# A change to a kernel

A Trainium2 kernel in Tile for eight cores. Each change is traced through the code before it is run; then its result is given, and at the end why.

## The inputs

From the reference program:

~~~python
D_MODEL = 1024
BATCH = 1
SEQ = 512
DEPTH = 1
HEAD_DIM = 64
A_HEADS = 4
A_VDIM = 2 * HEAD_DIM
B_HEADS = 8
B_KV_HEADS = 2
B_GROUP = B_HEADS // B_KV_HEADS
A_OUT = A_HEADS * A_VDIM
B_OUT = B_HEADS * HEAD_DIM
D_MIX = A_OUT + B_OUT
A_QK = A_HEADS * 2 * HEAD_DIM
B_Q = B_HEADS * HEAD_DIM
B_KV = B_KV_HEADS * HEAD_DIM
SPLITS = (A_QK, A_QK, A_OUT, B_Q, B_KV, B_KV)
D_IN_PROJ = sum(SPLITS)
Q_BLOCK = 128
GRID_W = 64
ROPE_THETA = 10000.0
EPS = 1e-6
N_EXPERTS = 32
TOP_K = 4
D_EXPERT = 1024
SWIGLU_LIMIT = 7.0
SWIGLU_ALPHA = 1.702
MOE_BLOCK = 256
kernel_name = "hymba_diffattn_axialgqa_moe_encoder"
_drawn_inputs = setup_float32
def setup_float32(seed: int = 0) -> dict:
    key = jax.random.key(0)
    ks = jax.random.split(key, 24)
    f = jnp.float32
    def nrm(k, shape, scale):
        return jax.random.normal(k, shape, f) * scale
    def gain(k, shape):
        return 1.0 + 0.02 * jax.random.normal(k, shape, f)
    L = DEPTH
    return {
        "x": jax.random.normal(ks[0], (BATCH, SEQ, D_MODEL), f),
        "norm1_g": gain(ks[1], (L, D_MODEL)),
        "w_in": nrm(ks[2], (L, D_MODEL, D_IN_PROJ), D_MODEL ** -0.5),
        "a_qnorm_g": gain(ks[3], (L, HEAD_DIM)),
        "a_knorm_g": gain(ks[4], (L, HEAD_DIM)),
        "a_lq1": nrm(ks[5], (L, HEAD_DIM), 0.1),
        "a_lk1": nrm(ks[6], (L, HEAD_DIM), 0.1),
        "a_lq2": nrm(ks[7], (L, HEAD_DIM), 0.1),
        "a_lk2": nrm(ks[8], (L, HEAD_DIM), 0.1),
        "a_subln_g": gain(ks[9], (L, A_VDIM)),
        "b_qnorm_g": gain(ks[10], (L, HEAD_DIM)),
        "b_knorm_g": gain(ks[11], (L, HEAD_DIM)),
        "w_out": nrm(ks[12], (L, D_MIX, D_MODEL), D_MIX ** -0.5),
        "norm2_g": gain(ks[13], (L, D_MODEL)),
        "router_w": nrm(ks[14], (L, D_MODEL, N_EXPERTS), D_MODEL ** -0.5),
        "router_b": nrm(ks[15], (L, N_EXPERTS), 0.01),
        "w_gate": nrm(ks[16], (L, N_EXPERTS, D_MODEL, D_EXPERT), D_MODEL ** -0.5),
        "b_gate": nrm(ks[17], (L, N_EXPERTS, D_EXPERT), 0.01),
        "w_up": nrm(ks[18], (L, N_EXPERTS, D_MODEL, D_EXPERT), D_MODEL ** -0.5),
        "b_up": nrm(ks[19], (L, N_EXPERTS, D_EXPERT), 0.01),
        "w_down": nrm(ks[20], (L, N_EXPERTS, D_EXPERT, D_MODEL), D_EXPERT ** -0.5),
        "b_down": nrm(ks[21], (L, N_EXPERTS, D_MODEL), 0.01),
    }
def setup_float32(seed=0):
    import zlib
    import numpy as np
    out = dict(_drawn_inputs(seed))
    spreads = {}
    factors = {'a_lq1': 98.944,
     'b_qnorm_g': 8.0,
     'b_knorm_g': 6.511,
     'b_gate': 8.0,
     'b_up': 23.065,
     'b_down': 8.0,
     'a_knorm_g': 3.071,
     'router_b': 2.729}
    for name, (base, spread) in spreads.items():
        noise = np.random.default_rng([zlib.crc32(name.encode()), seed]).standard_normal(out[name].shape)
        drawn = base * np.exp(spread * noise) if base else spread * noise
        out[name] = __import__('jax').numpy.asarray(drawn.astype(out[name].dtype))
    for name, factor in factors.items():
        out[name] = (out[name] * factor).astype(out[name].dtype)
    return out
def setup_inputs():
    return {k: jnp.asarray(v).astype(jnp.bfloat16) for k, v in setup_float32(0).items()}
~~~

## The kernel

This version passes the check below. Parts that the changes do not touch are left out, as marked.

~~~python
import math
import numpy as np
import concourse.bass as bass
import concourse.tile as tile
from concourse import mybir
F32 = mybir.dt.float32
I32 = mybir.dt.int32
F16 = mybir.dt.float16
BF16 = mybir.dt.bfloat16
ALU = mybir.AluOpType
ACTF = mybir.ActivationFunctionType
AX = mybir.AxisListType
E = mybir.EngineType
GROUPS = [list(range(8))]
CAP = 112
PACK = 256
NW = 16
EPS = 1e-6
DEPTH = 4
def input_shard_spec():
    ax = ("core_a", "core_b", "hbm")
    return {
        "w_gate": (None, ax, None, None),
        "w_up": (None, ax, None, None),
        "w_down": (None, ax, None, None),
        "b_gate": (None, ax, None),
        "b_up": (None, ax, None),
    }
def _tables():
# ... lines 30 to 33 left out
    blk = (p[:, None] // 16 == np.arange(8)[None, :]).astype(np.float32)
    c16 = np.concatenate([ident, upper, iota, blk], axis=1).astype(np.float16)
    pos = (4 * p[:, None] + np.arange(4)[None, :]).astype(np.float32)
    f1 = (10000.0 ** (-(np.arange(0, 64, 2, dtype=np.float32) / 64))).astype(np.float32)
# ... lines 38 to 47 left out
def kernel(tc, ins, outs):
    nc = tc.nc
    V, A, T, G, SP = nc.vector, nc.scalar, nc.tensor, nc.gpsimd, nc.sync
# ... lines 51 to 57 left out
    with (
        tc.sbuf_pool(name="w", bufs=NW) as wp,
        tc.sbuf_pool(name="const", bufs=1) as cp,
        tc.manual_schedule(engines={E.PE, E.Activation, E.DVE, E.SP, E.Pool}),
    ):
        pp_cm = tc.psum_pool(name="ps", bufs=8)
        psum = {"pool": pp_cm.__enter__()}
        def bank(dt=F32, n=None):
            n = n or (512 if dt == F32 else 1024)
            return psum["pool"].tile([128, n], dt, tag="bank", name="bank")
        c16 = cp.tile([128, 264 + CAP], F16, name="c16")
        id16, upper = c16[:, 0:128], c16[:, 128:256]
        ones_ = cp.tile([128, 128], F16, name="ones_")
        ones16 = ones_[:]
        iota1 = c16[:, 256 : 256 + CAP]
        c32 = cp.tile([128, 256], F32, name="c32")
        id32, fold = c32[:, 0:128], c32[:, 128:256]
        rowp = cp.tile([74, 128], BF16, name="rowp")
        colp = cp.tile([128, 74], F32, name="colp")
        rw = cp.tile([128, 4, 32], BF16, name="rw")
        rw32 = cp.tile([128, 4, 32], F32, name="rw32")
        rb = cp.tile([128, 32], BF16, name="rb")
        xr = cp.tile([128, 512], BF16, name="xr")
        bd = cp.tile([32, 1024], BF16, name="bd")
        lq = cp.tile([128, 4, 64], BF16, name="lq")
        sel = cp.tile([128, 256], F16, name="sel")
        wz = cp.tile([128, 512], F16, name="wz")
        G.memset(wz[:], 0.0)
        id16b = cp.tile([128, 128], BF16, name="id16b")
        xb = cp.tile([128, 512], F32, name="xb")
        g_all = cp.tile([128, 4, 32], F16, name="g_all")
        h2_all = cp.tile([128, 4, 2, 512], BF16, name="h2_all")
        order = []
        for what, e in (("gu", 0), ("gu", 1), ("d", 0), ("gu", 2), ("d", 1), ("d", 2), ("gu", 3), ("d", 3)):
            for b in range(2):
                if what == "gu":
                    order += [(n, e, b, (slice(2 * p, 2 * p + 2), slice(0, 512))) for n in ("w_gate", "w_up") for p in range(4)]
                else:
                    for c in range(2):
                        order += [("w_down", e, b, (slice(4 * p, 4 * p + 4), slice(256 * c, 256 * c + 256))) for p in range(2)]
        chunk = {}
        issued = []
        def after(d, i):
            tc.add_manual_dep(
                d.ins, i.ins.name, mybir.DependencyInfo(mybir.DependencyClass.Sync, mybir.DependencyReason.DATA), reason="pace",
            )
        def stream(n, gate=None):
            for _ in range(min(n, len(order) - len(issued))):
                name, e, half, (ks, ns) = order[len(issued)]
                if (name, e, half) not in chunk:
                    chunk[name, e, half] = wp.tile([128, 8, 512], BF16, tag="w", name="wchunk")
                t = chunk[name, e, half]
                src = ins[name][0, e].rearrange("(k p) n -> p k n", p=128)[:, :, half * 512 : half * 512 + 512]
                d = SP.dma_start(out=t[:, ks, ns], in_=src[:, ks, ns])
                if len(issued) >= DEPTH:
                    after(d, issued[-DEPTH])
                if gate is not None:
                    after(d, gate)
                    gate = None
                issued.append(d)
        tick = cp.tile([1, 8], F32, name="tick")
        def sent(i):
            return G.memset(tick[:, i : i + 1], 0.0)
        def warm(n):
            w = bank()
            for _ in range(n):
                T.matmul(w[:], lhsT=id16, rhs=wz[:], start=True, stop=True)
        A.preload_act_table_set("natural_log_exp_and_others")
        if True:
            ap_cm = tc.sbuf_pool(name="attn", bufs=1)
            ap_ = ap_cm.__enter__()
            x_sb = wp.tile([128, 4, 1024], BF16, tag="w", name="x_sb")
            w_sb = wp.tile([128, 8, 448], BF16, tag="w", name="w_sb")
            wout = wp.tile([128, 8, 512], BF16, tag="w", name="wout")
            rope = ap_.tile([128, 2, 4, 2, 32], F32, name="rope")
            gain = ap_.tile([128, 4, 64], BF16, name="gain")
            g1row = ap_.tile([8, 128], BF16, name="g1row")
# ... lines 135 to 152 left out
            G.dma_start(out=rope[:], in_=rope_d[:].rearrange("p (a t v f) -> p a t v f", a=2, t=4, v=2))
            for i, n in enumerate(("a_knorm_g", "b_knorm_g", "a_qnorm_g", "b_qnorm_g")):
                G.dma_start(out=gain[:, i, :], in_=ins[n][0].partition_broadcast(128))
            wov = ins["w_out"][0].rearrange("(k p) n -> p k n", p=128)
# ... lines 157 to 163 left out
            ]
            small += [(lq[:, i, :], ins[n][0].partition_broadcast(128)) for i, n in enumerate(("a_lq1", "a_lq2", "a_lk1", "a_lk2"))]
            small += [(rw[:], ins["router_w"][0][bass.ds(half_d * 512, 512), :].rearrange("(k p) n -> p k n", p=128))]
            small += [(rb[:], ins["router_b"][0].partition_broadcast(128)), (bd[:], ins["b_down"][0]), (sel[:], sel_d[:])]
            for i, (dst, src) in enumerate(small):
                SP.dma_start(out=dst, in_=src)
                if i % 2:
                    stream(1)
            stream(13)
            gq = ap_.tile([128, 4, 64], F32, name="gq")
            gs_ = ap_.tile([128, 4, 64], F32, name="gs_")
            T1 = ap_.tile([128, 2, 4, 2, 64], F32, name="T1")
            T2 = ap_.tile([128, 2, 4, 2, 64], F32, name="T2")
# ... lines 177 to 181 left out
                for v in range(2):
                    for dst, gg, cs in ((T1, gq, 0), (T2, gs_, 1)):
                        G.tensor_tensor(
                            out=dst[:, i, :, v, :].rearrange("p t (h f) -> p t h f", h=2),
                            in0=gg[:, 2 * i + v, :].rearrange("p (h f) -> p h f", h=2).unsqueeze(1).to_broadcast([128, 4, 2, 32]),
                            in1=rope[:, cs, :, v, :].unsqueeze(2).to_broadcast([128, 4, 2, 32]),
                            op=ALU.mult,
                        )
            G.memset(ones_[:], 1.0)
            G.tensor_copy(out=xr[:], in_=x_sb[:].rearrange("p t d -> p (t d)")[:, bass.ds(pid * 512, 512)])
            G.tensor_copy(out=id32, in_=id16)
            for h in range(2):
                G.tensor_tensor(out=fold[:, 64 * h : 64 * h + 64], in0=id16[:, 0:64], in1=id16[:, 64:128], op=ALU.add)
            w16 = ap_.tile([128, 8, 448], F16, name="w16")
            g1big = ap_.tile([128, 8, 128], BF16, name="g1big")
            qkT = ap_.tile([128, 2, 512], F16, name="qkT")
            va = ap_.tile([128, 4, 192], F16, name="va")
            xT = ap_.tile([128, 8, 512], BF16, name="xT")
            junk = ap_.tile([128, 1024], BF16, name="junk")
            ss1 = ap_.tile([128, 4], F32, name="ss1")
            rx = ap_.tile([128, 4], F32, name="rx")
            epsb = ap_.tile([128, 4], F32, name="epsb")
            V.tensor_copy(out=id16b[:], in_=id16)
            pcol = bank(BF16)
            T.transpose(pcol[:, 0:8], g1row[:], id16b[0:8, 0:8])
            A.copy(g1big[:], pcol[:, 0:8].unsqueeze(2).to_broadcast([128, 8, 128]))
            for t in range(4):
                pt = bank(BF16)
                for k in range(8):
                    T.transpose(pt[:, k * 128 : k * 128 + 128], x_sb[:, t, k * 128 : k * 128 + 128], id16b[:])
# ... lines 212 to 225 left out
            def qk_proj(i):
                ws = slice(128 * i, 128 * i + 128)
                pq = bank()
                for t in range(4):
                    for k in range(8):
                        T.matmul(pq[:, t * 128 : t * 128 + 128], lhsT=xT[:, k, t * 128 : t * 128 + 128], rhs=w16[:, k, ws], start=k == 0, stop=k == 7)
                qk[i] = pq
            def v_proj(t0):
                pv = bank()
                for t in (t0, t0 + 1):
                    for k in range(8):
                        T.matmul(pv[:, (t - t0) * 192 : (t - t0) * 192 + 192], lhsT=xT[:, k, t * 128 : t * 128 + 128], rhs=w16[:, k, 256:448], start=k == 0, stop=k == 7)
                return pv
            def v_out(t0, pv):
                for t in (t0, t0 + 1):
                    A.activation(va[:, t, :], pv[:, (t - t0) * 192 : (t - t0) * 192 + 192], ACTF.Copy, scale=rx[:, t : t + 1])
            def rotate(i):
                pq = qk[i]
                sq = rp.tile([128, 512], F32, name="sq")
                A.activation(sq[:], pq[:], ACTF.Square)
                a = rp.tile([128, 512], F32, name="ra")
                b = rp.tile([128, 512], F32, name="rb_")
# ... lines 248 to 254 left out
                s = rp.tile([128, 8], F32, name="s8")
                V.reduce_sum(out=s[:], in_=sq[:].rearrange("p (v f) -> p v f", v=8), axis=AX.X)
                V.scalar_tensor_tensor(
                    out=s[:].rearrange("p (t v) -> p t v", v=2), in0=s[:].rearrange("p (t v) -> p t v", v=2), scalar=1.0 / 64,
# ... lines 259 to 263 left out
            def finish_qk(i):
                qk16 = rp.tile([128, 4, 128], F16, name="qk16")
                V.tensor_tensor(
                    out=qk16[:].rearrange("p t (v f) -> p (t v) f", v=2),
                    in0=ra[i][:].rearrange("p (v f) -> p v f", v=8),
                    in1=s8[i][:].unsqueeze(2).to_broadcast([128, 8, 64]),
                    op=ALU.mult,
                )
                pt = bank(F16)
                for t in range(4):
                    T.transpose(pt[:, t * 128 : t * 128 + 128], qk16[:, t, :], id16)
                A.copy(qkT[:, i, :], pt[:, 0:512])
            qk_proj(0)
            qk_proj(1)
            pv0 = v_proj(0)
            warm(10)
            rotate(0)
            rotate(1)
# ... lines 282 to 285 left out
            finish_qk(1)
            warm(4)
            rp_cm.__exit__(None, None, None)
            lg_all = cp.tile([128, 4, 2, 33], F32, name="lg_all")
            o_send = cp.tile([128, 4, 2, 192], F16, name="o_send")
            o_recv = cp.tile([128, 8, 192], F16, name="o_recv")
            cc_cm = tc.collective(replica_groups=GROUPS, shared_outs=[o_recv[:], h2_all[:], lg_all[:]], sems=4)
            cc = cc_cm.__enter__()
            def send(cc, i, dst, src, **pattern):
                inc = cc.remote_dma_broadcast_einops(dst, src, remote_sem=cc.sems[i], **pattern)
                cc.wait_inc(cc.sems[i], inc, acquire=[dst])
            units = [(t, br) for t in range(4) for br in range(2)]
            with tc.sbuf_pool(name="sm", bufs=4) as sp_:
                Ps, dens, PTs = {}, {}, {}
                for i in range(len(units) + 3):
                    if i < 8:
                        t, br = units[i]
                        b0 = br * 64
                        s_ps = bank()
                        T.matmul(s_ps[:], lhsT=qkT[b0 : b0 + 64, 1, t * 128 : t * 128 + 128], rhs=qkT[b0 : b0 + 64, 0, :], start=True, stop=True)
                        nm = sp_.tile([128, 1], F32, name="nm")
                        V.tensor_reduce(out=nm[:], in_=s_ps[:], axis=AX.X, op=ALU.max, negate=True)
                        P = sp_.tile([128, 512], F16, name="P")
                        den = sp_.tile([128, 1], F32, name="den")
                        A.activation(P[:], s_ps[:], ACTF.Exp, bias=nm[:], accum_out=den[:])
                        Ps[i], dens[i] = P, den
                    if 0 <= i - 2 < 8:
                        j = i - 2
                        pt = bank(F16)
                        for kt in range(4):
                            T.transpose(pt[:, kt * 128 : kt * 128 + 128], Ps[j][:, kt * 128 : kt * 128 + 128], id16)
                        PT = sp_.tile([128, 512], F16, name="PT")
                        V.tensor_copy(out=PT[:], in_=pt[:, 0:512])
                        V.reciprocal(out=dens[j][:], in_=dens[j][:])
                        PTs[j] = PT
                    if 0 <= i - 3 < 8:
                        j = i - 3
                        t, br = units[j]
                        c0, cn = (0, 128) if br == 0 else (128, 64)
                        o_ps = bank()
                        for kt in range(4):
                            T.matmul(o_ps[:, 0:cn], lhsT=PTs[j][:, kt * 128 : kt * 128 + 128], rhs=va[:, kt, c0 : c0 + cn], start=kt == 0, stop=kt == 3)
                        A.activation(o_send[:, t, :, c0 : c0 + cn], o_ps[:, 0:cn].unsqueeze(1).to_broadcast([128, 2, cn]), ACTF.Copy, scale=dens[j][:])
            send(cc, 0, o_recv[:], o_send[:].rearrange("p t h f -> p (t h) f"), rearrange="R p S f -> S p R f")
            stream(11, sent(0))
            ap_cm.__exit__(None, None, None)
            bp_cm = tc.sbuf_pool(name="rows", bufs=1, reuse_waits="tile")
            ap_ = bp_cm.__enter__()
            pcol = bank(BF16)
            T.transpose(pcol[:, 0:73], rowp[0:73, :], id16b[0:73, 0:73])
            A.copy(colp[:, 0:73], pcol[:, 0:73])
            V.tensor_scalar(out=colp[:, 32:64], in0=colp[:, 32:64], scalar1=1.0, scalar2=None, op0=ALU.add)
            subg = colp[:, 72:73]
            lp = cp.tile([128, 2, 64], F32, name="lp")
            ls = cp.tile([128, 2], F32, name="ls")
            neglam = cp.tile([128, 1], F32, name="neglam")
            V.tensor_tensor(out=lp[:], in0=lq[:, 0:2, :], in1=lq[:, 2:4, :], op=ALU.mult)
            V.reduce_sum(out=ls[:], in_=lp[:], axis=AX.X)
            A.activation(ls[:], ls[:], ACTF.Exp)
            V.tensor_sub(out=neglam[:], in0=ls[:, 1:2], in1=ls[:, 0:1])
            V.tensor_scalar(out=neglam[:], in0=neglam[:], scalar1=-0.2, scalar2=None, op0=ALU.add)
            V.tensor_tensor(out=rw32[:], in0=rw[:], in1=colp[:, bass.ds(64 + half_d * 4, 4)].unsqueeze(2).to_broadcast([128, 4, 32]), op=ALU.mult)
            warm(12)
            junk = ap_.tile([128, 512], BF16, name="junk2")
            od = ap_.tile([128, 4, 128], F32, name="od")
            oc = ap_.tile([128, 4, 128], F16, name="oc")
            sso = ap_.tile([128, 4], F32, name="sso")
            orv = o_recv[:].rearrange("p (h c) f -> p h c f", c=2)
            V.scalar_tensor_tensor(out=od[:], in0=orv[:, :, 1, 0:128], scalar=neglam[:], in1=orv[:, :, 0, 0:128], op0=ALU.mult, op1=ALU.add)
            ob = ap_.tile([128, 8, 64], F16, name="ob")
            A.copy(ob[:], o_recv[:, :, 128:192])
            for j in range(2):
                A.activation(junk[:, j * 128 : j * 128 + 128], od[:, j, :], ACTF.Square, accum_out=sso[:, j : j + 1])
# ... lines 359 to 361 left out
            oT = ap_.tile([128, 8, 128], F16, name="oT")
            ptt = bank(F16)
            for j in range(4):
                T.transpose(ptt[:, j * 128 : 128 + j * 128], ob[:, 2 * j : 2 * j + 2, :].rearrange("p a f -> p (a f)"), id16)
            V.tensor_copy(out=oT[:, 4:8, :], in_=ptt[:, 0:512].rearrange("p (j n) -> p j n", j=4))
            V.tensor_tensor(out=oc[:], in0=od[:], in1=sso[:].unsqueeze(2).to_broadcast([128, 4, 128]), op=ALU.mult)
            y_ps = bank()
            def out_proj(j, first, last):
                T.matmul(y_ps[:], lhsT=oT[:, j, :], rhs=wout[:, j, :], start=first, stop=last)
            for j in range(4, 8):
                out_proj(j, j == 4, False)
            ptt = bank(F16)
            for j in range(4):
                T.transpose(ptt[:, j * 128 : j * 128 + 128], oc[:, j, :], id16)
            V.tensor_scalar(out=oT[:, 0:4, :], in0=ptt[:, 0:512].rearrange("p (j n) -> p j n", j=4), scalar1=subg, scalar2=None, op0=ALU.mult)
            for j in range(4):
                out_proj(j, False, j == 3)
            x1 = ap_.tile([128, 512], F32, name="x1")
            x1b = ap_.tile([128, 512], BF16, name="x1b")
            lgm = ap_.tile([128, 33], F32, name="lgm")
            xT1 = ap_.tile([128, 4, 128], F32, name="xT1")
            h2v = h2_all[:].rearrange("p t h f -> p (t h) f")
            for q in range(2):
                qs = slice(256 * q, 256 * q + 256)
                V.tensor_add(out=x1[:, qs], in0=y_ps[:, qs], in1=xr[:, qs])
                A.copy(x1b[:, qs], x1[:, qs])
                send(cc, 1 + q, h2v[:, :, qs], x1b[:, qs], repeat="R p f -> S p R f")
            for q in range(2):
                pxt = bank()
                for j in range(2):
                    T.transpose(pxt[:, j * 128 : j * 128 + 128], x1[:, 256 * q + j * 128 : 256 * q + j * 128 + 128], id32)
                V.tensor_copy(out=xT1[:, 2 * q : 2 * q + 2], in_=pxt[:, 0:256].rearrange("p (j r) -> p j r", j=2))
            A.activation(junk[:], x1[:], ACTF.Square, accum_out=lgm[:, 32:33])
            l_ps = bank()
            for j in range(4):
                T.matmul(l_ps[:, 0:32], lhsT=xT1[:, j], rhs=rw32[:, j, :], start=j == 0, stop=j == 3)
            V.tensor_copy(out=lgm[:, 0:32], in_=l_ps[:, 0:32])
            send(cc, 3, lg_all[:].rearrange("p t h f -> p (t h) f"), lgm[:], repeat="R p f -> S p R f")
            cc_cm.__exit__(None, None, None)
            stream(8, sent(1))
            bp_cm.__exit__(None, None, None)
        pp_cm.__exit__(None, None, None)
        with tc.sbuf_pool(name="moe", bufs=1, reuse_waits="tile") as mp, tc.sbuf_pool(name="moe2", bufs=2, reuse_waits="tile") as mp2:
            pm_cm = tc.psum_pool(name="pm", bufs=2, reuse_waits="tile")
            psum["pool"] = pm_cm.__enter__()
            pa_cm = tc.psum_pool(name="pa", bufs=1, reuse_waits="tile")
            pa = pa_cm.__enter__()
            gu_cm = tc.psum_pool(name="gu", bufs=1, reuse_waits="tile")
            gu_ = gu_cm.__enter__()
            gu = [gu_.tile([128, 512], F32, name="gu%d" % i) for i in range(4)]
            for i, t in enumerate(gu):
                if i % 2:
                    A.copy(t[:], wz[:])
                else:
                    V.memset(t[:], 0.0)
            warm(7)
            mine = bass.ds(pid * 4, 4)
            lgs = mp.tile([128, 4, 33], F32, name="lgs")
            lg = mp.tile([128, 4, 32], F32, name="lg")
            r2 = mp.tile([128, 4], F32, name="r2")
            top = mp.tile([128, 4, 8], F32, name="top")
            V.tensor_tensor(out=lgs[:], in0=lg_all[:, :, 0, :], in1=lg_all[:, :, 1, :], op=ALU.add)
            A.activation(r2[:], lgs[:, :, 32], ACTF.Ln, scale=1.0 / 1024, bias=EPS)
            A.activation(r2[:], r2[:], ACTF.Exp, scale=-0.5)
            h2n = mp.tile([128, 4, 2, 512], BF16, name="h2n")
            for h in range(2):
                for t in range(4):
                    if t < 2:
                        A.activation(h2n[:, t, h, :], h2_all[:, t, h, :], ACTF.Copy, scale=r2[:, t : t + 1])
                    else:
                        G.tensor_scalar(out=h2n[:, t, h, :], in0=h2_all[:, t, h, :], scalar1=r2[:, t : t + 1], scalar2=0.0, op0=ALU.mult, op1=ALU.add)
            V.tensor_tensor(out=lg[:], in0=lgs[:, :, 0:32], in1=r2[:].unsqueeze(2).to_broadcast([128, 4, 32]), op=ALU.mult)
            V.tensor_tensor(out=lg[:], in0=lg[:], in1=rb[:].unsqueeze(1).to_broadcast([128, 4, 32]), op=ALU.add)
            for t in range(4):
                V.max(out=top[:, t, :], in_=lg[:, t, :])
            stream(len(order))
            wg = {k[1:]: v for k, v in chunk.items() if k[0] == "w_gate"}
            wu = {k[1:]: v for k, v in chunk.items() if k[0] == "w_up"}
            wd = {k[1:]: v for k, v in chunk.items() if k[0] == "w_down"}
            mask = mp.tile([128, 4, 4], F16, name="mask")
            V.tensor_tensor(out=mask[:], in0=lg[:, :, mine], in1=top[:, :, 3:4].to_broadcast([128, 4, 4]), op=ALU.is_ge)
            rk = bank()
            mv = mask[:].rearrange("p t e -> p (t e)")
            T.matmul(rk[:, 0:16], lhsT=upper, rhs=mv, start=True, stop=False, skip_group_check=True)
            for t in range(4):
                n = 4 - t
                T.matmul(
                    rk[:, 4 * (t + 1) : 20].rearrange("p (t e) -> p t e", e=4),
                    lhsT=ones16,
                    rhs=mask[:, t : t + 1, :].to_broadcast([128, n, 4]),
                    start=False, stop=t == 3, skip_group_check=True,
                )
            rank1 = mp.tile([128, 16], F32, name="rank1")
            rank16 = mp.tile([128, 16], F16, name="rank16")
            gself = mp.tile([128, 16], F32, name="gself")
            cnt = mp.tile([1, 4], I32, name="cnt")
            V.tensor_scalar(out=cnt[:], in0=rk[0:1, 16:20], scalar1=1.0, scalar2=float(CAP), op0=ALU.max, op1=ALU.min)
            V.scalar_tensor_tensor(out=rank1[:], in0=rk[:, 0:16], scalar=1.0, in1=mv, op0=ALU.add, op1=ALU.mult)
            shp = [T.shape_register(e) for e in range(4)]
            T.move_shape(shp, [[(1, T.value_load(cnt[0:1, e : e + 1], min_val=1, max_val=CAP))] for e in range(4)])
            S = mp.tile([128, 4, 4, CAP], BF16, name="S")
            for t in range(4):
                for e in range(4):
                    c = 4 * t + e
                    V.tensor_scalar(out=S[:, t, e, :], in0=iota1, scalar1=rank1[:, c : c + 1], scalar2=None, op0=ALU.is_equal)
            ex = mp.tile([128, 4, 32], F32, name="ex")
            em = mp.tile([128, 4, 32], F32, name="em")
            gsum = mp.tile([128, 4], F32, name="gsum")
            V.tensor_tensor(out=ex[:], in0=lg[:], in1=top[:, :, 0:1].to_broadcast([128, 4, 32]), op=ALU.subtract)
            A.activation(ex[:], ex[:], ACTF.Exp)
            A.preload_act_table_set("sigmoid_and_others")
            V.tensor_tensor(out=em[:], in0=lg[:], in1=top[:, :, 3:4].to_broadcast([128, 4, 32]), op=ALU.is_ge)
            V.tensor_tensor(out=em[:], in0=em[:], in1=ex[:], op=ALU.mult)
            V.reduce_sum(out=gsum[:], in_=em[:], axis=AX.X)
            V.reciprocal(out=gsum[:], in_=gsum[:])
            V.tensor_tensor(out=g_all[:], in0=em[:], in1=gsum[:].unsqueeze(2).to_broadcast([128, 4, 32]), op=ALU.mult)
            V.tensor_copy(out=gself[:].rearrange("p (t e) -> p t e", e=4), in_=g_all[:, :, mine])
            V.tensor_copy(out=rank16[:], in_=rank1[:])
            Sgp = mp.tile([128, 4, 3 * CAP], F16, name="Sgp")
            Sg3 = mp.tile([128, 4, CAP], F16, name="Sg3")
            yT = mp.tile([128, 8, 3 * CAP], BF16, name="yT")
            G.memset(Sgp[:], 0.0)
            G.memset(yT[:], 0.0)
            tot = mp.tile([128, 4], F32, name="tot")
            V.tensor_copy(out=tot[:], in_=rk[:, 16:20])
            offf = mp.tile([128, 2], F32, name="offf")
            off_i = mp.tile([1, 2], I32, name="off_i")
            d2 = mp.tile([128, 1], F32, name="d2")
            G.tensor_scalar(out=offf[:], in0=tot[:, 0:2], scalar1=float(CAP), scalar2=0.0, op0=ALU.min, op1=ALU.add)
            G.tensor_tensor(out=offf[:, 1:2], in0=offf[:, 0:1], in1=offf[:, 1:2], op=ALU.add)
            G.tensor_copy(out=off_i[:], in_=offf[0:1, :])
            G.tensor_scalar(out=d2[:], in0=offf[:, 1:2], scalar1=float(CAP - PACK), scalar2=0.0, op0=ALU.add, op1=ALU.max)
            G.tensor_tensor(out=tot[:, 2:3], in0=tot[:, 2:3], in1=d2[:], op=ALU.add)
            def offsets(eng):
                return [0] + [eng.value_load(off_i[0:1, i : i + 1], min_val=0, max_val=(i + 1) * CAP) for i in range(2)]
            off_g = offsets(G)
            for e in range(4):
                for t in range(4):
                    c = 4 * t + e
                    dst = Sgp[:, t, bass.ds(off_g[e], CAP)] if e < 3 else Sg3[:, t, :]
                    G.tensor_scalar(out=dst, in0=iota1, scalar1=rank1[:, c : c + 1], scalar2=gself[:, c : c + 1], op0=ALU.is_equal, op1=ALU.mult)
            selo = mp.tile([128, 256], F16, name="selo")
            blk1 = mp.tile([128, 1], F32, name="blk1")
            G.tensor_copy(out=blk1[:], in_=c16[:, bass.ds(pid + 256 + CAP, 1)])
            G.tensor_scalar(out=selo[:], in0=sel[:], scalar1=blk1[:], scalar2=0.0, op0=ALU.mult, op1=ALU.add)
            def residual():
                pgt = bank()
                for t in range(4):
                    T.matmul(pgt[0:32, 0:64], lhsT=g_all[:, t, :], rhs=selo[:, 64 * t : 64 * t + 64], start=t == 0, stop=t == 3)
                gT = mp.tile([32, 64], F16, name="gT")
                V.tensor_copy(out=gT[:], in_=pgt[0:32, 0:64])
                pbd = bank()
                for h in range(2):
                    hs = slice(64 * h, 64 * h + 64)
                    for t in range(4):
                        T.matmul(pbd[hs, :], lhsT=selo[:, 64 * t : 64 * t + 64], rhs=h2_all[:, t, h, :], start=t == 0, stop=False)
                    T.matmul(pbd[hs, :], lhsT=gT[:], rhs=bd[:, 512 * h : 512 * h + 512], start=False, stop=True)
                A.copy(xb[:], pbd[:])
            most = mp.tile([1, 1], F32, name="most")
            full = mp.tile([1, 5], F32, name="full")
            extra = mp.tile([1, 1], F32, name="extra")
            extra_i = mp.tile([1, 1], I32, name="extra_i")
            V.tensor_reduce(out=most[:], in_=tot[0:1, :], axis=AX.X, op=ALU.max)
            V.tensor_scalar(out=full[:], in0=iota1[0:1, 0:5], scalar1=float(CAP), scalar2=most[:], op0=ALU.mult, op1=ALU.is_lt)
            V.reduce_sum(out=extra[:], in_=full[:], axis=AX.X)
            V.tensor_copy(out=extra_i[:], in_=extra[:])
            xe = mp.tile([128, 8, 4, CAP], BF16, name="xe")
            for h in range(2):
                pg = gu
                for t, jj in [(t, jj) for t in range(4) for jj in range(4)] if h == 0 else [(t, jj) for jj in range(4) for t in range(4)]:
                    for e in range(4):
                        T.matmul(
                            pg[jj][:, e * CAP : e * CAP + CAP].shape_from_register(shp[e]),
                            lhsT=h2n[:, t, h, jj * 128 : jj * 128 + 128],
                            rhs=S[:, t, e, :].shape_from_register(shp[e]),
                            start=t == 0 and e == 0, stop=t == 3 and e == 3, skip_group_check=True,
                        )
                for jj in range(4):
                    dst, src = xe[:, 4 * h + jj].rearrange("p e s -> p (e s)"), pg[jj][:, 0 : 4 * CAP]
                    g2 = colp[:, 64 + 4 * h + jj : 65 + 4 * h + jj]
                    if jj % 2:
                        A.activation(dst, src, ACTF.Copy, scale=g2)
                    else:
                        V.tensor_scalar(out=dst, in0=src, scalar1=g2, scalar2=None, op0=ALU.mult)
            ST = mp.tile([128, 3, 4, 128], F16, name="ST")
            mid = mp.tile([128, 4, 8, CAP], BF16, name="mid")
            n4 = 4 * CAP
            turn = [0]
            def next_pair():
                turn[0] ^= 2
                return gu[turn[0]], gu[turn[0] + 1]
            def gate_up(e, b):
                glu(e, b, *gate_up_mm(e, b))
            def bank4(ps):
                return ps[:, 0 : 4 * CAP].rearrange("p (j s) -> p j s", j=4)
            def gate_up_mm(e, b, fill=False):
                pgate, pup = next_pair()
                for ps, w in ((pgate, wg[e, b]), (pup, wu[e, b])):
                    for k in range(8):
                        for j in range(4):
                            T.matmul(
                                ps[:, j * CAP : j * CAP + CAP].shape_from_register(shp[e]),
                                lhsT=w[:, k, j * 128 : j * 128 + 128],
                                rhs=xe[:, k, e, :].shape_from_register(shp[e]),
                                start=k == 0 and j == 0, stop=k == 7 and j == 3, skip_group_check=True,
                            )
                        if fill and k % 4 == 1:
                            warm(1)
                return pgate, pup
            def glu(e, b, pgate, pup):
                c0 = e * 8 + b * 4
                gb = mp2.tile([128, 4, CAP], BF16, name="gb")
                ub = mp2.tile([128, 4, CAP], BF16, name="ub")
                sg = mp2.tile([128, 4, CAP], BF16, name="sg")
                def bias(c):
                    return colp[:, c : c + 4].unsqueeze(2).to_broadcast([128, 4, CAP])
# ... lines 578 to 582 left out
                V.tensor_tensor(out=ub[:], in0=bank4(pup), in1=bias(32 + c0), op=ALU.add)
                V.tensor_scalar(out=ub[:], in0=ub[:], scalar1=8.0, scalar2=-6.0, op0=ALU.min, op1=ALU.max)
                if (e, b) != (3, 1):
                    V.tensor_tensor(out=gb[:], in0=gb[:], in1=sg[:], op=ALU.mult)
                V.tensor_tensor(out=mid[:, e, 4 * b : 4 * b + 4, :], in0=ub[:], in1=gb[:], op=ALU.mult)
            def back(i):
                n = 128 if i < 2 else CAP
                pst = bank(F16)
                for t in range(4):
                    src = Sgp[:, t, 128 * i : 128 * i + 128] if i < 2 else Sg3[:, t, :]
                    T.transpose(pst[0:n, t * 128 : t * 128 + 128], src, id16)
                A.copy(ST[0:n, i].rearrange("p t m -> p (t m)"), pst[0:n, 0:512])
            fin = mp.tile([128, 512], BF16, name="fin")
            ov = out.rearrange("(R r) d -> r R d", r=64)
            y = mp.tile([128, 3, 1024], BF16, name="y")
            def down_t(e):
                for half_, ps in enumerate(next_pair()):
                    w = wd[e, half_]
                    for j in range(4):
                        for k in range(8):
                            T.matmul(
                                ps[:, j * CAP : j * CAP + CAP].shape_from_register(shp[e]),
                                lhsT=w[:, k, j * 128 : j * 128 + 128],
                                rhs=mid[:, e, k, :].shape_from_register(shp[e]),
                                start=k == 0, stop=k == 7,
                            )
                    A.copy(yT[:, 4 * half_ : 4 * half_ + 4, bass.ds(off_a[e], CAP)], bank4(ps))
            def down_last(e):
                pair_ = next_pair()
                for ks in (range(4), range(4, 8)):
                    for half_, ps in enumerate(pair_):
                        for k in ks:
                            for j in range(4):
                                T.matmul(
                                    ps[:, j * CAP : j * CAP + CAP].shape_from_register(shp[e]),
                                    lhsT=wd[e, half_][:, k, j * 128 : j * 128 + 128],
                                    rhs=mid[:, e, k, :].shape_from_register(shp[e]),
                                    start=k == 0 and j == 0, stop=k == 7 and j == 3, skip_group_check=True,
                                )
                        if ks[-1] == 7:
                            A.copy(yT[:, 4 * half_ : 4 * half_ + 4, bass.ds(off_a[e], CAP)], bank4(ps))
            def turn_back(h, banks):
                for i, pt in enumerate(banks):
                    for j in range(4):
                        T.transpose(pt[:, j * 128 : j * 128 + 128], yT[:, 4 * h + j, 128 * i : 128 * i + 128], id16b[:])
                    dst = y[:, i, 512 * h : 512 * h + 512]
                    if i:
                        V.tensor_copy(out=dst, in_=pt[:, 0:512])
                    else:
                        A.copy(dst, pt[:, 0:512])
            def down(n0, n, py, ks):
                w, c0 = wd[3, n0 // 512], n0 % 512
                for k in ks:
                    T.matmul(py[0:CAP, 0:n], lhsT=mid[:, 3, k, :], rhs=w[:, k, c0 : c0 + n], start=k == 0, stop=k == 7)
            def down_out(n0, n, py):
                A.copy(y[0:CAP, 2, n0 : n0 + n], py[0:CAP, 0:n])
            def pair(pool):
                return [pool.tile([128, 512], F32, tag="pc%d" % j, name="pc%d" % j) for j in range(2)]
            def combine(pc, i, q, start, stop, n=128):
                for t in range(4):
                    T.matmul(
                        pc[t // 2][:, 256 * (t % 2) : 256 * (t % 2) + 256], lhsT=ST[0:n, i, t], rhs=y[0:n, i, 256 * q : 256 * q + 256],
                        start=start and t % 2 == 0, stop=stop and t % 2 == 1, skip_group_check=True,
                    )
            chunks = [(0, 256), (256, 256), (512, 256), (768, 128), (896, 128)]
            part_ = wp.tile([128, 4096], BF16, tag="w", name="part")
            part = [part_[:, 4 * n0 : 4 * n0 + 4 * n].rearrange("p (t f) -> p t f", t=4) for n0, n in chunks]
            acc = wp.tile([128, 4, 2, 512], BF16, tag="w", name="acc")
            def half(q, j):
                return acc[:, q, j]
            def early(q, pc):
                for i in range(2):
                    combine(pc, i, q, i == 0, i == 1)
                A.copy(half(q, 0), pc[0][:])
                V.tensor_copy(out=half(q, 1), in_=pc[1][:])
            def preload(q, j, pc):
                T.matmul(pc[j][:], lhsT=id16b[:], rhs=half(q, j), start=True, stop=False, skip_group_check=True)
            def finish(i, pc):
                n0, n = chunks[i]
                c0 = n0 % 256
# ... lines 663 to 697 left out
                def load(i, name, b):
                    SP.dma_start(out=spare[i][:], in_=ins[name][0][e1, :, 512 * b : 512 * b + 512].rearrange("o (k p) n -> p (o k) n", p=128))
                def flip(src, dst):
                    pt = bank(BF16)
                    for k in range(8):
                        T.transpose(pt[:, k * CAP : k * CAP + CAP], src[:, 128 * k : 128 * k + 128], id16b[0:CAP, 0:CAP])
                    V.tensor_copy(out=dst, in_=pt[:, 0 : 8 * CAP].rearrange("p (k s) -> p k s", k=8))
# ... lines 705 to 766 left out
            spare = [wp.tile([128, 8, 512], BF16, tag="w", name="spare") for _ in range(2)]
# ... lines 768 to 778 left out
            recv_ = wp.tile([128, 4096], BF16, tag="w", name="recv")
            recv = [recv_[:, 4 * n0 : 4 * n0 + 4 * n].rearrange("p (t f) -> p t f", t=4) for n0, n in chunks]
            fin_all = wp.tile([128, 4096], BF16, tag="w", name="fin_all")
# ... lines 782 to 787 left out
            def down_part(i, ks):
                if ks[0] == 0:
                    py[i] = bank()
                down(*chunks[i], py[i], ks)
                if ks[-1] == 7:
                    down_out(*chunks[i], py[i])
# ... lines 794 to 820 left out
~~~

## The check

Each version is built for the chip and then run in the instruction-level simulator with its race detector on. The run must end, and the outputs must be finite and agree with the reference within bounds. A version can fail by a data race, a semaphore race, a deadlock, NaN or inf, wrong values, a read of memory that it has not written, or a refusal by the build. The simulator fills memory that was never written with NaN and refuses most reads of bytes that still belong to an earlier tile. Tile gives a tile its slot at its first write; tiles of one tag take their slots in the order in which the code first writes them, while other ready work may be reordered; a deadlock over slots is found when the kernel is built.

## Change 1, to the kernel above

~~~diff
--- before.py
+++ after.py
@@ -83,6 +83,7 @@
         sel = cp.tile([128, 256], F16, name="sel")
         wz = cp.tile([128, 512], F16, name="wz")
         G.memset(wz[:], 0.0)
+        iota1b = cp.tile([128, CAP], BF16, name="iota1b")
         id16b = cp.tile([128, 128], BF16, name="id16b")
         xb = cp.tile([128, 512], F32, name="xb")
         g_all = cp.tile([128, 4, 32], F16, name="g_all")
@@ -188,6 +189,7 @@
                             op=ALU.mult,
                         )
             G.memset(ones_[:], 1.0)
+            G.tensor_copy(out=iota1b[:], in_=iota1)
             G.tensor_copy(out=xr[:], in_=x_sb[:].rearrange("p t d -> p (t d)")[:, bass.ds(pid * 512, 512)])
             G.tensor_copy(out=id32, in_=id16)
             for h in range(2):
@@ -327,7 +329,7 @@
                             T.matmul(o_ps[:, 0:cn], lhsT=PTs[j][:, kt * 128 : kt * 128 + 128], rhs=va[:, kt, c0 : c0 + cn], start=kt == 0, stop=kt == 3)
                         A.activation(o_send[:, t, :, c0 : c0 + cn], o_ps[:, 0:cn].unsqueeze(1).to_broadcast([128, 2, cn]), ACTF.Copy, scale=dens[j][:])
             send(cc, 0, o_recv[:], o_send[:].rearrange("p t h f -> p (t h) f"), rearrange="R p S f -> S p R f")
-            stream(11, sent(0))
+            stream(8, sent(0))
             ap_cm.__exit__(None, None, None)
             bp_cm = tc.sbuf_pool(name="rows", bufs=1, reuse_waits="tile")
             ap_ = bp_cm.__enter__()
@@ -385,7 +387,8 @@
                 qs = slice(256 * q, 256 * q + 256)
                 V.tensor_add(out=x1[:, qs], in0=y_ps[:, qs], in1=xr[:, qs])
                 A.copy(x1b[:, qs], x1[:, qs])
-                send(cc, 1 + q, h2v[:, :, qs], x1b[:, qs], repeat="R p f -> S p R f")
+                if q == 0:
+                    send(cc, 1, h2v[:, :, qs], x1b[:, qs], repeat="R p f -> S p R f")
             for q in range(2):
                 pxt = bank()
                 for j in range(2):
@@ -397,6 +400,7 @@
                 T.matmul(l_ps[:, 0:32], lhsT=xT1[:, j], rhs=rw32[:, j, :], start=j == 0, stop=j == 3)
             V.tensor_copy(out=lgm[:, 0:32], in_=l_ps[:, 0:32])
             send(cc, 3, lg_all[:].rearrange("p t h f -> p (t h) f"), lgm[:], repeat="R p f -> S p R f")
+            send(cc, 2, h2v[:, :, 256:512], x1b[:, 256:512], repeat="R p f -> S p R f")
             cc_cm.__exit__(None, None, None)
             stream(8, sent(1))
             bp_cm.__exit__(None, None, None)
@@ -409,12 +413,16 @@
             gu_cm = tc.psum_pool(name="gu", bufs=1, reuse_waits="tile")
             gu_ = gu_cm.__enter__()
             gu = [gu_.tile([128, 512], F32, name="gu%d" % i) for i in range(4)]
-            for i, t in enumerate(gu):
-                if i % 2:
-                    A.copy(t[:], wz[:])
-                else:
-                    V.memset(t[:], 0.0)
-            warm(7)
+            def zero(t):
+                T.matmul(t[:], lhsT=id16, rhs=wz[:], start=True, stop=True)
+            for t in gu:
+                zero(t)
+            warm(4)
+            Sgp = mp.tile([128, 4, 3 * CAP], F16, name="Sgp")
+            Sg3 = mp.tile([128, 4, CAP], F16, name="Sg3")
+            yT = mp.tile([128, 8, 3 * CAP], BF16, name="yT")
+            G.memset(Sgp[:], 0.0)
+            G.memset(yT[:], 0.0)
             mine = bass.ds(pid * 4, 4)
             lgs = mp.tile([128, 4, 33], F32, name="lgs")
             lg = mp.tile([128, 4, 32], F32, name="lg")
@@ -457,13 +465,22 @@
             cnt = mp.tile([1, 4], I32, name="cnt")
             V.tensor_scalar(out=cnt[:], in0=rk[0:1, 16:20], scalar1=1.0, scalar2=float(CAP), op0=ALU.max, op1=ALU.min)
             V.scalar_tensor_tensor(out=rank1[:], in0=rk[:, 0:16], scalar=1.0, in1=mv, op0=ALU.add, op1=ALU.mult)
+            tot = mp.tile([128, 4], F32, name="tot")
+            V.tensor_copy(out=tot[:], in_=rk[:, 16:20])
+            pg1 = [bank(), bank()] + [pa.tile([128, 512], F32, tag="pc%d" % j, name="pc%d" % j) for j in range(2)]
+            for t in pg1:
+                zero(t)
             shp = [T.shape_register(e) for e in range(4)]
-            T.move_shape(shp, [[(1, T.value_load(cnt[0:1, e : e + 1], min_val=1, max_val=CAP))] for e in range(4)])
+            clamped = "clamped to these bounds by the op that makes it"
+            _, counts = nc.values_load_multi_w_load_instructions(
+                cnt[0:1, 0:4], engines=(E.PE,), min_val=1, max_val=CAP, skip_runtime_bounds_check_because=clamped,
+            )
+            T.move_shape(shp, [[(1, n)] for n in counts])
             S = mp.tile([128, 4, 4, CAP], BF16, name="S")
             for t in range(4):
                 for e in range(4):
                     c = 4 * t + e
-                    V.tensor_scalar(out=S[:, t, e, :], in0=iota1, scalar1=rank1[:, c : c + 1], scalar2=None, op0=ALU.is_equal)
+                    V.tensor_scalar(out=S[:, t, e, :], in0=iota1b[:], scalar1=rank1[:, c : c + 1], scalar2=None, op0=ALU.is_equal)
             ex = mp.tile([128, 4, 32], F32, name="ex")
             em = mp.tile([128, 4, 32], F32, name="em")
             gsum = mp.tile([128, 4], F32, name="gsum")
@@ -477,13 +494,6 @@
             V.tensor_tensor(out=g_all[:], in0=em[:], in1=gsum[:].unsqueeze(2).to_broadcast([128, 4, 32]), op=ALU.mult)
             V.tensor_copy(out=gself[:].rearrange("p (t e) -> p t e", e=4), in_=g_all[:, :, mine])
             V.tensor_copy(out=rank16[:], in_=rank1[:])
-            Sgp = mp.tile([128, 4, 3 * CAP], F16, name="Sgp")
-            Sg3 = mp.tile([128, 4, CAP], F16, name="Sg3")
-            yT = mp.tile([128, 8, 3 * CAP], BF16, name="yT")
-            G.memset(Sgp[:], 0.0)
-            G.memset(yT[:], 0.0)
-            tot = mp.tile([128, 4], F32, name="tot")
-            V.tensor_copy(out=tot[:], in_=rk[:, 16:20])
             offf = mp.tile([128, 2], F32, name="offf")
             off_i = mp.tile([1, 2], I32, name="off_i")
             d2 = mp.tile([128, 1], F32, name="d2")
@@ -517,17 +527,9 @@
                         T.matmul(pbd[hs, :], lhsT=selo[:, 64 * t : 64 * t + 64], rhs=h2_all[:, t, h, :], start=t == 0, stop=False)
                     T.matmul(pbd[hs, :], lhsT=gT[:], rhs=bd[:, 512 * h : 512 * h + 512], start=False, stop=True)
                 A.copy(xb[:], pbd[:])
-            most = mp.tile([1, 1], F32, name="most")
-            full = mp.tile([1, 5], F32, name="full")
-            extra = mp.tile([1, 1], F32, name="extra")
-            extra_i = mp.tile([1, 1], I32, name="extra_i")
-            V.tensor_reduce(out=most[:], in_=tot[0:1, :], axis=AX.X, op=ALU.max)
-            V.tensor_scalar(out=full[:], in0=iota1[0:1, 0:5], scalar1=float(CAP), scalar2=most[:], op0=ALU.mult, op1=ALU.is_lt)
-            V.reduce_sum(out=extra[:], in_=full[:], axis=AX.X)
-            V.tensor_copy(out=extra_i[:], in_=extra[:])
             xe = mp.tile([128, 8, 4, CAP], BF16, name="xe")
             for h in range(2):
-                pg = gu
+                pg = pg1 if h else gu
                 for t, jj in [(t, jj) for t in range(4) for jj in range(4)] if h == 0 else [(t, jj) for jj in range(4) for t in range(4)]:
                     for e in range(4):
                         T.matmul(
@@ -543,6 +545,14 @@
                         A.activation(dst, src, ACTF.Copy, scale=g2)
                     else:
                         V.tensor_scalar(out=dst, in0=src, scalar1=g2, scalar2=None, op0=ALU.mult)
+            most = mp.tile([1, 1], F32, name="most")
+            full = mp.tile([1, 5], F32, name="full")
+            extra = mp.tile([1, 1], F32, name="extra")
+            extra_i = mp.tile([1, 1], I32, name="extra_i")
+            V.tensor_reduce(out=most[:], in_=tot[0:1, :], axis=AX.X, op=ALU.max)
+            V.tensor_scalar(out=full[:], in0=iota1[0:1, 0:5], scalar1=float(CAP), scalar2=most[:], op0=ALU.mult, op1=ALU.is_lt)
+            V.reduce_sum(out=extra[:], in_=full[:], axis=AX.X)
+            V.tensor_copy(out=extra_i[:], in_=extra[:])
             ST = mp.tile([128, 3, 4, 128], F16, name="ST")
             mid = mp.tile([128, 4, 8, CAP], BF16, name="mid")
             n4 = 4 * CAP
~~~

### Trace

1. Hunks in order.
 - `iota1b`, [128, 112] BF16, is added to `const`, filled by one Pool copy from `iota1`.
 - `stream(11, sent(0))` becomes `stream(8, sent(0))`: SP DMAs, tag `w`.
 - The second half of the `x1b` broadcast (`cc.sems[2]`) moves behind the logits broadcast (`cc.sems[3]`).
 - The four `gu` banks are zeroed by `zero` (TensorE) instead of ScalarE and VectorE; `warm(7)` becomes `warm(4)`; `Sgp`, `Sg3`, `yT` and two Pool memsets move up.
 - `tot` moves up; `pg1` takes two `bank` tiles and `pc0`, `pc1` from `pa`, all zeroed by PE; the counts come from one multi-load.
 - `S` compares `iota1b`.
 - Old `Sgp`, `yT` and `tot` lines go.
 - `pg = pg1 if h else gu`; the `most`..`extra_i` block moves behind `xe`.

2. `iota1b`. The writer is `G.tensor_copy(out=iota1b[:], in_=iota1)`, and the only reader is `V.tensor_scalar(out=S[...], in0=iota1b[:], scalar1=rank1...)`. A later Pool line copies `id16` out of the same `c16` tile, whose load is in left-out lines. Does BF16 lose an index? The table is 112 wide and ranks count up to 112; BF16 holds integers through 256, so equality with the fp32 `rank1` is unchanged. Both operands are SBUF on VectorE, at partition 0.

3. Space. Does 224 B break SBUF? `w` is 16 x 8192 = 131072. The printed `const` tiles, padded to 32 B, come to about 27360 with `iota1b`. The printed `moe` tiles come to about 48736 (`h2n` 8192, `xe` 7168, `mid` 7168, `y` 6144, `yT` 5376, `S` 3584, `ST` 3072, `Sgp` 2688, and the rest small). `moe2` is 6 x 896 = 5376. The sum is 212544, against about 208 KiB, the trn2 figure that the Trainium skill's SBUF page gives after the descriptor scratch. The printed lines fit by a few hundred bytes. Tiles in left-out lines cannot be counted, so a small risk of refusal remains and the step does not establish one.

4. The stream. `order` has 4 x 16 + 4 x 8 = 96 pieces. `stream(13)` and the per-small calls are unchanged; three pieces move from the first gated call to later ones. `stream(len(order))` still issues whatever is left before `wg`, `wu` and `wd` are built. Can the tag order change? The chunk tiles keep the sequence of `order`, and no other `w` tile is first written between the shortened call and `stream(len(order))`. `part_`, `acc` and the spares still follow. `issued[-DEPTH]` is positional and unaffected. No slot cycle appears.

5. The sends. Is a semaphore count disturbed? Each `send(cc, i, ...)` waits on its own `cc.sems[i]` for its own `inc`, so swapping 3 and 2 shares nothing. The source `x1b[:, 256:512]` was written by `A.copy(x1b[:, qs], x1[:, qs])` at q = 1, and nothing writes it again before the moved send. The destination slice `h2v[:, :, 256:512]` is the old `qs`. `acquire=[dst]` comes before `cc_cm.__exit__` and before the first `h2_all` read in `h2n`. All cores run the same sequence 0, 1, 3, 2, so none waits for a transfer that another holds back behind a wait for it.

6. Early memsets. `Sgp` and `yT` now come first in the `moe` pool, on ground that `rows` held. Could Pool overwrite `x1` or `x1b` in use? `x1` is read by PE transposes and the ScalarE Square, and `x1b` by the two sends; these are traced accesses of tiles in a released pool, and `reuse_waits="tile"` puts their completion before the new writer. Later writes to `Sgp` are Pool's own `ds(off_g[e], CAP)` writes. The later `yT` writes that are printed are ScalarE copies of a tracked tile. `Sg3` gets its full [128, 4, 112] in the e = 3 trips.

7. `zero` on `gu`. `T.matmul(t[:], lhsT=id16, rhs=wz[:], start=True, stop=True)` takes F16 by F16 with an fp32 output of 512 columns, one bank exactly. `wz` was zeroed at the top. All 128 partitions receive 0. For h = 0 the first matmul per bank (t = 0, e = 0) has start, clearing the bits of the whole bank but not the data, as the Trainium skill's PSUM page says. The e = 1..3 matmuls then overwrite their own columns at clear bits, and t = 1..3 add. Columns past a count keep the written 0, so reading `pg[jj][:, 0 : 4 * CAP]` finds nothing unwritten.

8. Banks. PSUM holds `pm` 2 + `pa` 2 + `gu` 4 = 8. Walk tag `bank`: `warm(4)` takes slot 0, `rk` slot 1, `pg1[0]` slot 0, `pg1[1]` slot 1. The question is whether `zero(pg1[1])` waits for a reader of `rk` that comes after it. The `rk` readers are `cnt`, `rank1` and `V.tensor_copy(out=tot[:], in_=rk[:, 16:20])`; the last one now stands before `pg1`. All are VectorE instructions that need only the `rk` matmuls, issued earlier on PE. Had `tot` stayed put, this slot would have been in question; its move closes it.

9. Release of `pg1`. The last readers are the h = 1 evacuations. No printed line calls `bank()` between `pg1` and there: `residual`, `back` and `warm(1)` within `gate_up_mm` are only defined or come later. `pair` on `pc0`/`pc1` is likewise later. h = 1 runs jj outer: jj = 0 uses slot 0, jj = 1 slot 1, jj = 2 `pc0`, jj = 3 `pc1`; each starts at t = 0, e = 0 and stops at t = 3, e = 3. While ScalarE or VectorE reads one, PE writes another bank. The old wait of h = 1 on h = 0's evacuation goes with the shared banks, and nothing else depended on it.

10. Stale tails in `gu`. `next_pair` first returns `gu[2]`, `gu[3]`, whose past-count columns now hold h = 0 products or zero instead of h = 1 products. Both are finite, and `Sgp` and `Sg3` hold zeros for unused slots, so these columns carry no weight. PE waits for the h = 0 evacuation of those tiles.

11. Counts. `cnt` is an I32 [1, 4] clamped to 1..112 by the VectorE line before. The multi-load runs on PE, with `cnt` as a traced input, and `move_shape` takes four values as before. The builder call's unpacking is taken as written; the Trainium skill does not say.

12. `most` and `extra_i`. `tot[:, 2:3]` is updated by Pool in code before both the old and the new place, so the reduce sees the same four values. `iota1[0:1, 0:5]` stays F16 and intact. No printed line between the two places reads `extra_i`; its consumer is in left-out code further down.

13. Weighing. The riskiest new access is `zero(pg1[1])` on the slot of `rk`, closed by the moved `tot` copy. The remaining doubts are the narrow SBUF margin of step 3 and the new load call. No printed line leads to a race, a stale read or a wrong value, so the forecast is that the version will pass.

Verdict before the run: it passes the check (chance of passing: 80 in 100).

### Result

The version passed the check.

## Why change 1 passed

A near version read memory that it had not written, or went out of bounds:

~~~text
concourse.bass_interp.WorkerFailure: Worker process crashed during simulation: 1 (exit code 1), 2 (exit code 1), 3 (exit code 1), 4 (exit code 1), 5 (exit code 1), 6 (exit code 1), 7 (exit code 1), 8 (exit code 1)
Worker 1 raised RuntimeError: Attempt to read data for psum tensor bank_1056 (id: 52) accessed memory that's potentially conflicting with
- bank_772 (line 67, id: 50)
(The other workers' errors are in this exception's `raised`, and on stderr.)
~~~

From that version to this one:

~~~diff
--- before.py
+++ after.py
@@ -414,10 +414,9 @@
             gu_ = gu_cm.__enter__()
             gu = [gu_.tile([128, 512], F32, name="gu%d" % i) for i in range(4)]
-            for i, t in enumerate(gu):
-                if i % 2:
-                    A.copy(t[:], wz[:])
-                else:
-                    V.memset(t[:], 0.0)
-            warm(7)
+            def zero(t):
+                T.matmul(t[:], lhsT=id16, rhs=wz[:], start=True, stop=True)
+            for t in gu:
+                zero(t)
+            warm(4)
             Sgp = mp.tile([128, 4, 3 * CAP], F16, name="Sgp")
             Sg3 = mp.tile([128, 4, CAP], F16, name="Sg3")
@@ -467,4 +466,9 @@
             V.tensor_scalar(out=cnt[:], in0=rk[0:1, 16:20], scalar1=1.0, scalar2=float(CAP), op0=ALU.max, op1=ALU.min)
             V.scalar_tensor_tensor(out=rank1[:], in0=rk[:, 0:16], scalar=1.0, in1=mv, op0=ALU.add, op1=ALU.mult)
+            tot = mp.tile([128, 4], F32, name="tot")
+            V.tensor_copy(out=tot[:], in_=rk[:, 16:20])
+            pg1 = [bank(), bank()] + [pa.tile([128, 512], F32, tag="pc%d" % j, name="pc%d" % j) for j in range(2)]
+            for t in pg1:
+                zero(t)
             shp = [T.shape_register(e) for e in range(4)]
             clamped = "clamped to these bounds by the op that makes it"
@@ -491,6 +495,4 @@
             V.tensor_copy(out=gself[:].rearrange("p (t e) -> p t e", e=4), in_=g_all[:, :, mine])
             V.tensor_copy(out=rank16[:], in_=rank1[:])
-            tot = mp.tile([128, 4], F32, name="tot")
-            V.tensor_copy(out=tot[:], in_=rk[:, 16:20])
             offf = mp.tile([128, 2], F32, name="offf")
             off_i = mp.tile([1, 2], I32, name="off_i")
@@ -528,5 +530,5 @@
             xe = mp.tile([128, 8, 4, CAP], BF16, name="xe")
             for h in range(2):
-                pg = [bank(), bank()] + [pa.tile([128, 512], F32, tag="pc%d" % j, name="pc%d" % j) for j in range(2)] if h else gu
+                pg = pg1 if h else gu
                 for t, jj in [(t, jj) for t in range(4) for jj in range(4)] if h == 0 else [(t, jj) for jj in range(4) for t in range(4)]:
                     for e in range(4):
~~~

The easiest place to break was the second half of the gather. For h = 1 the products go to `pg1`, and each matmul writes only `pg[jj][:, e * CAP : e * CAP + CAP].shape_from_register(shp[e])`, as many columns as the count. The evacuation reads `pg[jj][:, 0 : 4 * CAP]`, all 448 columns. A count below 112 leaves a gap in the block of its expert.

`for t in pg1:` with `zero(t)` fills all 512 columns of each bank first. The start of the first gather matmul clears written-bits, not data (PSUM skill page), so the gap keeps 0.

The near version took its two `bank()` tiles inside the h loop and wrote nothing else to them. Its message reports a read of bank_1056 over bytes that may still be bank_772's. bank_1056 is likely one of those two tiles; bank_772 is likely the `warm` tile or `rk`, the earlier holders of the two `pm` slots. The rule, refusal of bytes that still belong to an earlier tile, comes from the check and the message. Its `gu` banks were already filled, by `A.copy` and `V.memset`; the kernel before change 1 used these same filled banks for both halves. What such a gap would do on a chip is not run.

The trace in hindsight. The forecast was right, but the risk named as riskiest was another one: step 13 chose the reuse of `rk`'s slot. Step 7 gives the deciding argument, yet for `gu` only; steps 8 and 9 track `pg1`'s slots and releases and never ask who writes its columns past the counts.

Step 2, "ranks count up to 112", is false: `cnt` is clamped to `CAP`, but `rank1` is not, and four tiles of 128 tokens allow 512. The comparison still holds. Step 5, "waits on its own", is false: the call only declares the count, and later accesses of the `acquire` buffers wait.

Step 3's 212544 bytes recount correctly. The pass settles its space doubt and step 11's multi-load, which was taken as written. The table values behind step 2 are left out.

To carry over. When a matmul whose width comes from a register moves to fresh PSUM tiles, check that every column the full-width evacuation reads has been written under the new tile first.
